# A change to a kernel

A Trainium2 kernel in raw Bass. Each change is traced through the code before it is run; then its result is given, and at the end why.

## The inputs

From the reference program:

~~~python
D_MODEL = 1024
BATCH = 1
SEQ = 1024
DEPTH = 2
DEC_BATCH = 8
DEC_SEQ = 1
PAST_LEN = 256
PAGE_SIZE = 128
N_A_LAYERS = DEPTH // 2
N_B_LAYERS = DEPTH - N_A_LAYERS
HG_HEADS = 8
HG_DK = D_MODEL // HG_HEADS
HG_DV = D_MODEL // HG_HEADS
CHUNK = 64
DA_HEADS = 4
DA_HEAD_DIM = D_MODEL // (2 * DA_HEADS)
Q_BLOCK = 128
N_BUCKETS = 32
MAX_DISTANCE = 128
D_FF = ((-(-8 * D_MODEL // 3)) + 255) // 256 * 256
EPS = 1e-6
kernel_name = 'yoco_hgrn2_diffattn_decode_step'
_drawn_inputs = setup_inputs
def setup_inputs(seed: int = 0) -> dict:
    key = jax.random.key(seed)
    ks = jax.random.split(key, 26)
    n_pages = PAST_LEN // PAGE_SIZE
    n_used = DEC_BATCH * n_pages
    n_pool = n_used + max(1, n_used // 4)
    f32 = jnp.float32
    def nrm(k, shape, scale):
        return jax.random.normal(k, shape, f32) * scale
    def gain(k, shape):
        return 1.0 + 0.02 * jax.random.normal(k, shape, f32)
    kv_shape = (n_pool, PAGE_SIZE, DA_HEADS, 2 * DA_HEAD_DIM)
    page_table = jax.random.permutation(ks[5], n_pool)[:n_used].reshape(DEC_BATCH, n_pages).astype(jnp.int32)
    return {
        'x_prompt': nrm(ks[0], (BATCH, SEQ, D_MODEL), 1.0),
        'x_sample': nrm(ks[1], (DEC_BATCH, DEC_SEQ, D_MODEL), 1.0),
        'cache_k': nrm(ks[2], kv_shape, 1.0),
        'cache_v': nrm(ks[3], kv_shape, 1.0),
        'state_hgrn': nrm(ks[4], (N_A_LAYERS, DEC_BATCH, HG_HEADS, HG_DK, HG_DV), 0.3),
        'page_table': page_table,
        'w_in_a': nrm(ks[6], (N_A_LAYERS, D_MODEL, 4 * D_MODEL), D_MODEL ** -0.5),
        'lower_bound': nrm(ks[7], (N_A_LAYERS + 1, D_MODEL), 0.1),
        'gnorm_a': gain(ks[8], (N_A_LAYERS, D_MODEL)),
        'w_out_a': nrm(ks[9], (N_A_LAYERS, D_MODEL, D_MODEL), D_MODEL ** -0.5),
        'w_q_b': nrm(ks[10], (N_B_LAYERS, D_MODEL, D_MODEL), D_MODEL ** -0.5),
        'lambda_q1': nrm(ks[11], (N_B_LAYERS, DA_HEAD_DIM), 0.1),
        'lambda_k1': nrm(ks[12], (N_B_LAYERS, DA_HEAD_DIM), 0.1),
        'lambda_q2': nrm(ks[13], (N_B_LAYERS, DA_HEAD_DIM), 0.1),
        'lambda_k2': nrm(ks[14], (N_B_LAYERS, DA_HEAD_DIM), 0.1),
        'subln_b': gain(ks[15], (N_B_LAYERS, 2 * DA_HEAD_DIM)),
        'w_out_b': nrm(ks[16], (N_B_LAYERS, D_MODEL, D_MODEL), D_MODEL ** -0.5),
        'kv_norm': gain(ks[17], (D_MODEL,)),
        'w_kv': nrm(ks[18], (D_MODEL, 2 * D_MODEL), D_MODEL ** -0.5),
        'rel_bias': nrm(ks[19], (N_BUCKETS, DA_HEADS), 0.5),
        'norm_mix': gain(ks[20], (DEPTH, D_MODEL)),
        'norm_ffn': gain(ks[21], (DEPTH, D_MODEL)),
        'w_gate_up': nrm(ks[22], (DEPTH, D_MODEL, 2 * D_FF), D_MODEL ** -0.5),
        'w_down': nrm(ks[23], (DEPTH, D_FF, D_MODEL), D_FF ** -0.5),
        'norm_final': gain(ks[24], (D_MODEL,)),
    }
def setup_inputs(seed=0):
    import zlib
    import numpy as np
    out = dict(_drawn_inputs(seed))
    spreads = {}
    factors = {'gnorm_a': 4.17,
     'lambda_q2': 64.0,
     'lambda_k2': 29.721,
     'subln_b': 28.805,
     'kv_norm': 2.875,
     'norm_ffn': 2.76,
     'norm_final': 7.886,
     'lambda_q1': 2.81}
    for name, (base, spread) in spreads.items():
        noise = np.random.default_rng([zlib.crc32(name.encode()), seed]).standard_normal(out[name].shape)
        drawn = base * np.exp(spread * noise) if base else spread * noise
        out[name] = __import__('jax').numpy.asarray(drawn.astype(out[name].dtype))
    for name, factor in factors.items():
        out[name] = (out[name] * factor).astype(out[name].dtype)
    return out
~~~

## The kernel

This version passes the check below. Parts that the changes do not touch are left out, as marked.

~~~python
import math
from contextlib import ExitStack
import numpy as np
import concourse.bass as bass
from concourse import mybir
F32 = mybir.dt.float32
F32R = mybir.dt.float32r
BF16 = mybir.dt.bfloat16
I32 = mybir.dt.int32
U16 = mybir.dt.uint16
ALU = mybir.AluOpType
ACT = mybir.ActivationFunctionType
AX = mybir.AxisListType.X
P = 128
D = 1024
C = D // P
SEQ = 1024
NB = SEQ // P
DEC = 8
T = SEQ + DEC
NT = 3
TS = T // NT
# ... lines 23 to 30 left out
EPS = 1e-6
# ... lines 32 to 51 left out
def build(nc, i, o):
    ctx = ExitStack()
    with ctx:
# ... lines 55 to 64 left out
        X = place("resid", [P, C, T])
        xh_at = cursor[0]
        XH = place("act_hi", [P, C, T], F32R)
        xl_at = cursor[0]
        XL = place("act_lo", [P, C, T], F32R)
        XH32 = at("act_hi_scratch", [P, C, T], F32, xh_at)
        XL32 = at("act_whole", [P, C, T], F32, xl_at)
# ... lines 72 to 76 left out
        RS = place("rstd", [P, T])
        ident = place("ident", [P, P])
        ones = place("ones", [P, P])
        pick = place("pick", [P, 16])
        CT = place("vectors", [P, 80])
        lbv = place("lower_bound_cols", [P, C])
        oml = place("one_minus_lb", [P, C])
        tmp8 = place("tmp8", [P, 3 * C])
        lam = place("lam", [P, 8])
        epst = place("eps_col", [P, 1])
        lnt = place("ln_table", [P, 1])
# ... lines 88 to 92 left out
        frs = place("final_rstd", [P, NB + 1])
# ... lines 94 to 99 left out
        PS = ctx.enter_context(nc.psum_tensor("ps", [P, 8, 512], F32))
        x_spill = nc.dram_tensor("x_spill", (P, C * T), F32, kind="Internal").ap()
# ... lines 102 to 122 stand in the diff
        proj_full = sem("proj_full")
        proj_free = sem("proj_free")
        ffn_down_full = sem("ffn_down_full")
# ... lines 126 to 234 left out
        xs_in = sem("xs_in")
        const_step = sem("const_step")
        consts = sem("consts")
        vec_in = sem("vec_in")
        vec_full = sem("vec_full")
        lam_full = sem("lam_full")
        ys_full = sem("ys_full")
        vec_ready = sem("vec_ready")
        vec_exp = sem("vec_exp")
        vec_step = sem("vec_step")
        chunk_in = [sem(f"chunk_in{c}") for c in range(C)]
        io_full = [sem(f"io_full{s}") for s in range(2)]
        io_copied = [sem(f"io_copied{s}") for s in range(2)]
        y_out = [sem(f"y_out{s}") for s in range(2)]
        OPENED = 1
        def vec(n):
            return CT[:, 8 * n:8 * n + 8]
        G_MIX0, G_MIX1, G_FFN0, G_FFN1, G_KV, G_FIN, G_GN, LB0, LB1 = range(9)
        SUBLN = 72
        def tile(t):
            return slice(t * TS, (t + 1) * TS)
# ... lines 256 to 269 left out
        xs = part("x_stage", [P, NB, D])
        xss = part("x_stage_sample", [DEC, D])
# ... lines 272 to 343 left out
        OR = at("o_rows", [DEC, D], F32, arena + 39936)
        RWS = [at(f"new_rows{s}", [DEC, D], F32, arena + 44032 + s * 4096) for s in range(2)]
        SQF = at("squares_b", [P, 3, SEQ], F32, arena + 52224)
        QR = at("q_rows", [DEC, D], F32, pb_at + 12288)
# ... lines 348 to 358 stand in the diff
            return NORMS.index(ph)
        def whole_before(ph):
            return C * WHOLE.index(ph)
        def hi_before(ph):
            return C * SCALINGS.index(ph)
        def groups_before(ph):
            return 2 * C * NT // 2 * PROJECTIONS.index(ph)
# ... lines 366 to 379 left out
        def rows_b(h, n):
            return () if h == 0 else (LAST_ROWS_B if h == AH - 1 else ROWS_B)[n]
        def fills(table, h, n):
# ... lines 383 to 393 stand in the diff
                sp.wait_ge(w_split, n + OPENED)
                for dst, src in parts:
                    sp.dma_start(dst, src).then_inc(w_staged, 16)
# ... lines 397 to 421 left out
            for b in range(NB):
                sp.dma_start(xs[:, b, :], x_rows[b]).then_inc(chunk_in[b], 16)
            sp.dma_start(xss[:], i["x_sample"].rearrange("b a d -> (b a) d")).then_inc(xs_in, 16)
# ... lines 425 to 455 left out
            def query(b):
                sp.dma_start(QBC[b % 2][:], bass.AP(q_rows.tensor, b * D, [[0, P], [1, D]])).then_inc(dq_in[b % 2], 16)
# ... lines 458 to 494 left out
            for b in range(NB):
                sp.wait_ge(io_copied[0], IO_BEFORE[0] + b + 1)
                sp.wait_ge(io_copied[1], IO_BEFORE[1] + b + 1)
                sp.dma_start(y_rows[b], YT[b][:]).then_inc(y_out[b % 2], 16)
            sp.wait_ge(io_copied[0], IO_BEFORE[0] + NB + 1)
# ... lines 500 to 503 left out
        def _(pool):
            pool.sem_inc(w_split, 1)
            k = [0]
            def step(ins):
                k[0] += 1
                ins.then_inc(const_step, 1)
                pool.wait_ge(const_step, k[0])
            g = nc.gpsimd
            step(g.memset(ident[:], 0.0))
# ... lines 513 to 521 stand in the diff
                step(g.memset(v, 1.0))
                step(g.affine_select(out=v, in_=v, compare_op=ALU.is_ge, fill=0.0, base=0,
                                     pattern=[[-bs, n], [0, half]], channel_multiplier=1))
                step(g.affine_select(out=v, in_=v, compare_op=ALU.is_ge, fill=0.0, base=half - 1,
                                     pattern=[[bs, n], [0, half]], channel_multiplier=-1))
            step(g.memset(dmask[:], 0.0))
            step(g.affine_select(out=dmask[:], in_=dmask[:], compare_op=ALU.not_equal, fill=1.0,
                                 base=0, pattern=[[-1, P]], channel_multiplier=1))
            step(g.memset(SA[:], 0.0))
            g.memset(stat[:], 0.0).then_inc(consts, 1)
# ... lines 532 to 537 stand in the diff
                    pool.wait_ge(norm_acc, (nth("kv") + 1) * (C - 1))
                pool.wait_ge(w_staged, n * 32 + 32)
                if gain is not None:
                    w3 = WST[:].rearrange("p (k n) -> p k n", k=C)
                    for u in range(4):
                        last = g.tensor_tensor(w3[:, 2 * u:2 * u + 2, :], w3[:, 2 * u:2 * u + 2, :],
                                               vec(gain)[:, 2 * u:2 * u + 2].unsqueeze(2).to_broadcast([P, 2, 256]), ALU.mult)
# ... lines 545 to 549 left out
                for part in parts:
                    last = g.tensor_tensor(hi[:, part], WST[:, part], ones[:, 0:1].to_broadcast([P, quarter]), ALU.mult)
# ... lines 552 to 560 left out
            def hg_decay(h):
                pool.wait_ge(hg_f_ready, h + 1)
                pool.wait_ge(s0_in, h * 16 + 16)
                g.tensor_tensor(S0[:], S0[:], F[:, SEQ:T].unsqueeze(2).to_broadcast([P, DEC, P]), ALU.mult).then_inc(hg_s0f, 1)
# ... lines 565 to 578 left out
        def _(pe):
# ... lines 580 to 592 left out
            def norm_sum(ph):
                pe.wait_ge(norm_acc, (nth(ph) + 1) * (C - 1))
                pe.matmul(PS[:, 6, :], ones[:], RS[:, 0:512], start=True, stop=True)
                pe.matmul(PS[:, 7, :], ones[:], RS[:, 512:SEQ], start=True, stop=True).then_inc(late_ss_full, 1)
            def norm_sum_sample(ph):
                pe.wait_ge(late_ln, 2 * LATE.index(ph) + 1)
                pe.matmul(PS[:, 6, 0:DEC], ones[:], RS[:, SEQ:T], start=True, stop=True).then_inc(late_ss_full, 1)
            def first_slab(ph, slot, signal, before, outs=2, sums_at=None, banks_after=None):
                wh = WH[slot][:].rearrange("p (k m n) -> p k m n", k=C, m=2)
                wl = WL[slot][:].rearrange("p (k m n) -> p k m n", k=C, m=2)
                for k in range(C):
                    pe.wait_ge(operand_split, hi_before(ph) + k + 1)
                    for m in range(outs):
                        for t in range(NT):
                            if k == 0 and banks_after:
                                pe.wait_ge(banks_after[0], banks_after[1] + 3 * m + t)
                            last = split_product(PS[:, 3 * m + t, 0:TS], wh[:, k, m, :], wl[:, k, m, :],
                                                 XH[:, k, tile(t)], XL[:, k, tile(t)], k == 0, k == C - 1)
# ... lines 611 to 615 left out
                        norm_sum(ph)
                    elif sums_at and k == sums_at + 1:
                        norm_sum_sample(ph)
# ... lines 619 to 629 stand in the diff
                    pe.wait_ge(w_split, n + 1 + OPENED)
                    if first and ph == "f0":
                        first_slab("ffn0", slot, ffn_gu_full, (proj_full, 24 + OPENED), sums_at=3, banks_after=(proj_free, 25))
                        return
                    if first:
                        pe.wait_ge(wob_free, 24)
                        pe.wait_ge(d_act, D_ACT["ss"])
                        first_slab("ffn1", slot, ffn_gu_full, None, sums_at=2)
                        return
                    for m in range(2):
                        for t in range(NT):
# ... lines 641 to 671 left out
                down(NPAIR - 1, (NPAIR - 1) % 2, (n0 + 3 * NPAIR - 1) % 2, n0 + 3 * NPAIR - 1,
                     (ffn_down_full, F * 12 + 24 * (NPAIR - 1) + OPENED))
            pe.sem_inc(ffn_down_free, 2)
# ... lines 675 to 700 stand in the diff
                group(s, m, t, t).then_inc(hg_full, 1)
                if m == 0 and t == 0:
                    retire(hg_full, idx)
# ... lines 704 to 706 left out
            def hg_norm(h):
                pe.wait_ge(hg_osq, h + 1)
                pe.wait_ge(hg_state_ready, (h + 1) * NB)
                for t in range(NT):
                    last = pe.matmul(PS[:, 5 + t, 0:TS], ones[:], RS[:, tile(t)], start=True, stop=True)
# ... lines 712 to 1033 left out
            def wob_group(w):
# ... lines 1035 to 1040 left out
                pe.wait_ge(operand_split, hi_before("wob") + C)
                if t == 2:
                    pe.wait_ge(d_dve, D_DVE["split"])
# ... lines 1044 to 1075 left out
            def fin_turn(b):
                for u in range(2):
                    if b >= 2:
                        pe.wait_ge(io_copied[u], IO_BEFORE[u] + b - 1)
                    for c in range(4):
                        last = pe.transpose(PS[:, 4 + 2 * u + b % 2, c * P:(c + 1) * P],
# ... lines 1082 to 1088 stand in the diff
                last = pe.matmul(dst, SQ[:, (C - 1) % SQN, span], ones[:, 0:1], start=False, stop=True)
            last.then_inc(fin_ss_full, 1)
            pe.wait_ge(fin_ready, C)
            for b in range(NB):
                fin_turn(b)
            for u in range(2):
                for c in range(4):
                    last = pe.transpose(PS[0:DEC, u, c * P:(c + 1) * P], XL32[:, 4 * u + c, SEQ:T], ident[:])
            last.then_inc(ys_full, 1)
        @block.scalar
        def _(act):
# ... lines 1100 to 1104 left out
                    ("lambda_k1", 75, 1), ("lambda_q2", 76, 1), ("lambda_k2", 77, 1)]
            for name, r, n in rows:
                src = bass.AP(i[name].tensor, 0, [[P, n], [1, P]])
# ... lines 1108 to 1138 stand in the diff
                a.activation(RS[:, 0:SEQ], PS[:, 6:8, :].rearrange("p u n -> p (u n)"), ACT.Ln, bias=epst[:],
                             scale=1.0 / D).then_inc(late_ln, 1)
                act.wait_ge(late_ss_full, 2 * LATE.index(ph) + 2)
                a.activation(RS[:, SEQ:T], PS[:, 6, 0:DEC], ACT.Ln, bias=epst[:], scale=1.0 / D).then_inc(late_ln, 1)
                act.wait_ge(late_ln, 2 * LATE.index(ph) + 2)
                a.activation(RS[:], RS[:], ACT.Exp, scale=-0.5).then_inc(late_rs, 1)
            def square(ph, m):
                if m >= SQN:
                    act.wait_ge(norm_acc, nth(ph) * (C - 1) + 1)
                a.activation(SQ[:, m % SQN, :], X[:, m, :], ACT.Square).then_inc(norm_sq, 1)
            def finish_projection(ph, norm_ph, gain):
                for m in range(C):
# ... lines 1151 to 1153 left out
                    a.activation(XH[:, m, :], X[:, m, :], ACT.Copy, scale=vec(gain)[:, m:m + 1]).then_inc(hi_ready, 1)
                    square(norm_ph, m)
            def finish_last():
                for m in range(C):
                    act.wait_ge(ffn_down_free, m * 3 + (2 * NPAIR * 12 + 24 * (NPAIR - 1) + 5))
                    square("fin", m)
                    a.activation(XL32[:, m, :], X[:, m, :], ACT.Copy, scale=vec(G_FIN)[:, m:m + 1]).then_inc(fin_ready, 1)
            def finish_first():
                for m in range(C):
                    act.wait_ge(ffn_down_free, m * 3 + (24 * (NPAIR - 1) + 5))
                    act.dma_start(x_spill[:, m * T:(m + 1) * T], X[:, m, :]).then_inc(x_spilled, 16)
                    a.copy(XH[:, m, :], X[:, m, :]).then_inc(hi_ready, 1)
                    square("kv", m)
            def split_hi(ph):
# ... lines 1168 to 1175 stand in the diff
                r, t = q // 3, q % 3
                if t == 0:
                    if r == 0 and h > 1:
# ... lines 1179 to 1190 left out
                a.activation(dst[:, tile(t)], PS[:, t, 0:TS], func).then_inc(hg_free, 1)
            def hg_gates(h):
                act.wait_ge(hg_free, h * 12 + 12)
                a.activation(F[:], F[:], ACT.Identity, scale=oml[:, h:h + 1], bias=lbv[:, h:h + 1]).then_inc(hg_f_ready, 1)
# ... lines 1195 to 1198 left out
                a.activation(K[h % 2][:], F[:], ACT.Identity, scale=-1.0, bias=ones[:, 0:1]).then_inc(hg_k_ready, 1)
            rs3 = RS[:].rearrange("p (t n) -> p t n", t=NT)
            def hg_rstd(h):
                act.wait_ge(hg_on_full, h + 1)
                a.activation(rs3, PS[:, 5:8, 0:TS], ACT.Ln, bias=epst[:], scale=1.0 / P).then_inc(hg_oln, 1)
                act.wait_ge(hg_oln, h + 1)
                a.activation(RS[:], RS[:], ACT.Exp, scale=-0.5).then_inc(hg_ors, 1)
# ... lines 1206 to 1208 left out
            def woa_hi(c, src):
                a.copy(XH[:, c, :], src).then_inc(hi_ready, 1)
            def hg_head(h, more):
                if not more:
                    act.wait_ge(hg_o_out, 16 * EARLY)
                    for c in range(EARLY):
                        act.dma_start(XL32[:, c, :], o_spill[:, c * T:(c + 1) * T]).then_inc(chunk_in[c], 16)
# ... lines 1216 to 1223 left out
                for u in range(2):
                    act.wait_ge(hg_vt_full, h * 2 + u + 1)
                    a.copy(VT[:, 4 * u:4 * u + 4, :], PS[:, 5 + u, :].rearrange("p (b n) -> p b n", b=4)).then_inc(hg_vt_ready, 1)
# ... lines 1227 to 1232 left out
                if not more:
                    for c in range(EARLY):
                        act.wait_ge(chunk_in[c], 32)
                        woa_hi(c, XL32[:, c, :])
                    act.wait_ge(hg_o_out, 16 * (EARLY + 1))
                    act.dma_start(XL32[:, EARLY, :], o_spill[:, EARLY * T:(EARLY + 1) * T]).then_inc(chunk_in[EARLY], 16)
# ... lines 1239 to 1241 left out
                for u in range(2):
                    act.wait_ge(hg_kst_full, h * 2 + u + 1)
                    a.copy(HKT[:, 4 * u:4 * u + 4, :], PS[:, 5 + u, :].rearrange("p (b n) -> p b n", b=4)).then_inc(hg_kst_ready, 1)
# ... lines 1245 to 1336 left out
            def at_exps(i):
                n = i % NB
                act.wait_ge(at_max, i + 1)
                for e in range(2):
                    last = a.activation(PB[:, i % 2 + e, 0:(n + 1) * P], PB[:, i % 2 + e, 0:(n + 1) * P], ACT.Exp,
                                        bias=stat[:, i % 2, e:e + 1], accum_out=stat[:, i % 2, 2 + e:3 + e])
# ... lines 1343 to 1351 left out
            def at_square(i):
# ... lines 1353 to 1355 left out
                a.activation(OSQ[:].rearrange("p (c n) -> p c n", c=2), QA[:, 2 * h:2 * h + 2, n * P:(n + 1) * P], ACT.Square,
                             scale=1.0 / 16, accum_out=ms[:, n:n + 1]).then_inc(at_ms, 1)
# ... lines 1358 to 1432 left out
            a.copy(DB[:], PS[0:64, 4, 0:PAST + 1]).then_inc(d_act, 1)
# ... lines 1434 to 1436 left out
            for c in (6, 7):
                a.copy(XH[:, c, EARLY_ROWS * P:SEQ], QA[:, c, EARLY_ROWS * P:SEQ]).then_inc(late_hi, 1)
            act.wait_ge(d_dve, D_DVE["max"])
            a.activation(DLG[:], DLG[:], ACT.Exp, bias=DST[:, 0:1], accum_out=DST[:, 1:2]).then_inc(d_act, 1)
# ... lines 1441 to 1444 left out
            a.copy(DAN[:], PS[:, 6, 0:64]).then_inc(d_act, 1)
            for s in range(2):
                act.wait_ge(new_turned, s + 1)
                a.copy(RWS[s][:].rearrange("p (u n) -> p u n", u=2), PS[0:DEC, 5:7, :]).then_inc(new_rows, 1)
            act.wait_ge(pv_full, DEC)
            a.copy(OR[:].rearrange("p (u n) -> p u n", u=2), PS[0:DEC, 3:5, :]).then_inc(d_act, 1)
            act.wait_ge(d_dve, D_DVE["o"])
            a.activation(DSQ[:], DO[:], ACT.Square).then_inc(d_act, 1)
            act.wait_ge(d_pe, D_PE["ss_full"])
            a.copy(DSQ[:].rearrange("p c b -> p (c b)"), PS[:, 3, 0:64]).then_inc(d_act, 1)
            act.wait_ge(d_dve, D_DVE["ss_sum"])
            a.activation(DRS[:], DRS[:], ACT.Ln, bias=epst[:], scale=1.0 / 256).then_inc(d_act, 1)
            act.wait_ge(d_act, D_ACT["rstd"])
            a.activation(DRS[:], DRS[:], ACT.Exp, scale=-0.5).then_inc(d_act, 1)
            act.wait_ge(d_dve, D_DVE["scaled"])
            a.copy(XH[:, :, SEQ:T], DG[:]).then_inc(d_act, 1)
# ... lines 1461 to 1464 left out
            for j in range(C):
                act.wait_ge(wob_free, 16 + j + 1)
                if j > 3:
                    act.wait_ge(norm_acc, nth("ffn1") * (C - 1) + j - 3)
                dst = SQF[:, (j - 1) % 3, :] if j else PS[:, 6:8, :].rearrange("p u n -> p (u n)")
                a.activation(dst, X[:, (j + 4) % C, 0:SEQ], ACT.Square).then_inc(norm_sq, 1)
            a.activation(SQS[:], X[:, :, SEQ:T], ACT.Square).then_inc(d_act, 1)
            for m in range(C):
                a.activation(XH[:, m, :], X[:, m, :], ACT.Copy, scale=vec(G_FFN1)[:, m:m + 1]).then_inc(hi_ready, 1)
# ... lines 1474 to 1479 left out
            a.activation(frs[0:DEC, NB:NB + 1], PS[0:DEC, 3, NB:NB + 1], ACT.Ln, bias=epst[0:DEC, :], scale=1.0 / D).then_inc(fin_ln, 1)
            act.wait_ge(fin_ln, 1)
            a.activation(frs[:, 0:NB], frs[:, 0:NB], ACT.Exp, scale=-0.5)
            a.activation(frs[0:DEC, NB:NB + 1], frs[0:DEC, NB:NB + 1], ACT.Exp, scale=-0.5).then_inc(fin_rs, 1)
            act.wait_ge(fin_rs, 1)
            for b in range(NB):
                act.wait_ge(io_full[0], IO_BEFORE[0] + b + 1)
                a.activation(YT[b][:, 0:512], PS[:, 4 + b % 2, :], ACT.Copy, scale=frs[:, b:b + 1]).then_inc(io_copied[0], 1)
            act.wait_ge(ys_full, 1)
            a.activation(YS[:], PS[0:DEC, 0:2, :].rearrange("p u n -> p (u n)"), ACT.Copy, scale=frs[0:DEC, NB:NB + 1]).then_inc(io_copied[0], 1)
        @block.vector
        def _(dve):
            v = nc.vector
            for signal in (at_logits, at_ot, pg_scored):
                dve.sem_inc(signal, 1)
            k = [0]
            def step(ins):
# ... lines 1497 to 1502 stand in the diff
            v.tensor_tensor(lam[:, 7:8], CT[:, 76:77], CT[:, 77:78], ALU.mult).then_inc(vec_ready, 1)
            step(v.tensor_scalar(lam[:, 4:6], CT[:, SUBLN:SUBLN + 2], 1.0 - LAM_INIT, None, ALU.mult))
# ... lines 1505 to 1548 stand in the diff
                v.tensor_tensor(XL[:, c, :], src, XH[:, c, :], ALU.subtract).then_inc(operand_split, 1)
            def out_add(first, count, full, free):
                for g in range(first, first + count):
                    m, t = g // 3, g % 3
                    dve.wait_ge(full, g + 1)
                    v.tensor_tensor(X[:, m, tile(t)], X[:, m, tile(t)], PS[:, t, 0:TS], ALU.add).then_inc(free, 1)
            def operand_rest(norm_ph, gain, m):
                dve.wait_ge(hi_ready, hi_before(norm_ph) + m + 1)
                v.scalar_tensor_tensor(out=XL[:, m, :], in0=X[:, m, :], scalar=vec(gain)[:, m:m + 1], in1=XH[:, m, :],
                                       op0=ALU.mult, op1=ALU.subtract).then_inc(operand_split, 1)
            def finish_projection(ph, norm_ph, gain):
                base = groups_before(ph)
                for m in range(C):
                    for t in range(NT):
                        q = NT * m + t
                        dve.wait_ge(proj_full, base + q + 1 + OPENED)
                        v.tensor_tensor(X[:, m, tile(t)], X[:, m, tile(t)], PS[:, q % 6, 0:TS], ALU.add).then_inc(proj_free, 1)
                    if 1 <= m < EARLY:
                        operand_rest(norm_ph, gain, m - 1)
                    if m in (3, 5):
                        sum_square(norm_ph, m // 2)
                for m in range(EARLY - 1, C):
# ... lines 1571 to 1577 stand in the diff
                                       op0=ALU.mult, op1=ALU.mult).then_inc(hg_on, 1)
            def hg_pairs(ap, l):
                return ap.rearrange("p (n u m) -> p n u m", u=2, m=LEVELS[l] // 2)
            def hg_totals(h, l):
                fine = TOT[l] if l else F
                n = SEQ >> (l + 1)
                pair = fine[:, 0:2 * n].rearrange("p (n u) -> p n u", u=2)
# ... lines 1585 to 1587 left out
                v.tensor_tensor(TOT[l + 1][:], pair[:, :, 0], pair[:, :, 1], ALU.mult).then_inc(hg_tot, 1)
            def hg_spread(h, l):
                half, n = LEVELS[l] // 2, SEQ // LEVELS[l]
                fine = TOT[l] if l else F
                tot = fine[:, 0:2 * n].rearrange("p (n u) -> p n u", u=2)
                q, k = hg_pairs(Q[h % 2][:, 0:SEQ], l)[:, :, 1, :], hg_pairs(K[h % 2][:, 0:SEQ], l)[:, :, 0, :]
# ... lines 1594 to 1597 left out
                v.tensor_tensor(k, k, tot[:, :, 1:2].to_broadcast([P, n, half]), ALU.mult).then_inc(hg_spread_done, 1)
# ... lines 1599 to 1605 left out
            def hg_sample(h, b):
                dve.wait_ge(hg_vb_full, h + 1)
                dve.wait_ge(hg_s0f, h + 1)
                v.scalar_tensor_tensor(out=S0[:, b, :], in0=PS[:, 5 + b // 4, (b % 4) * P:(b % 4 + 1) * P],
                                       scalar=K[h % 2][:, SEQ + b:SEQ + b + 1], in1=S0[:, b, :], op0=ALU.mult,
                                       op1=ALU.add).then_inc(hg_s1_ready, 1)
            def hg_state(h, c):
                kv = PS[:, 5 + c // 4, (c % 4) * P:(c % 4 + 1) * P]
                if c == 0:
# ... lines 1615 to 1617 left out
                    v.tensor_copy(ST[:, 0, :], kv).then_inc(hg_state_ready, 1)
                else:
                    dve.wait_ge(hg_tot, (h + 1) * NL)
                    dve.wait_ge(hg_state_ready, h * NB + c)
                    v.scalar_tensor_tensor(out=ST[:, c, :], in0=ST[:, c - 1, :], scalar=TOT[NL][:, c:c + 1], in1=kv,
                                           op0=ALU.mult, op1=ALU.add).then_inc(hg_state_ready, 1)
# ... lines 1624 to 1627 left out
            def hg_head(h, last=False):
# ... lines 1629 to 1631 left out
                v.tensor_tensor(Q[h % 2][:, 0:SEQ], Q[h % 2][:, 0:SEQ], F[:, 0:SEQ], ALU.mult).then_inc(hg_qp_ready, 1)
# ... lines 1633 to 1870 left out
            def wob_add(w):
# ... lines 1872 to 1874 left out
                dve.wait_ge(chunk_in[m], 48 if m < C - 1 else 32)
                v.tensor_tensor(X[:, m, cols], X[:, m, cols], PS[:, w % 3, 0:cols.stop - cols.start], ALU.add).then_inc(wob_free, 1)
# ... lines 1877 to 1879 left out
            dve.wait_ge(d_act, D_ACT["bias"])
            step(v.scalar_tensor_tensor(out=DLG[:], in0=PS[0:64, 3, 0:PAST + 1], scalar=SCALE, in1=DB[:],
                                        op0=ALU.mult, op1=ALU.add))
            v.tensor_reduce(DST[:, 0:1], DLG[:], AX, ALU.max, negate=True).then_inc(d_dve, 1)
# ... lines 1884 to 1887 left out
            v.tensor_scalar(DDG[:], ident[0:64, 0:64], DLG[:, PAST:PAST + 1], None, ALU.mult).then_inc(d_dve, 1)
            wob_add(0)
            for c in (6, 7):
                dve.wait_ge(late_hi, c - 5)
                v.tensor_tensor(XL[:, c, EARLY_ROWS * P:SEQ], QA[:, c, EARLY_ROWS * P:SEQ], XH[:, c, EARLY_ROWS * P:SEQ],
                                ALU.subtract).then_inc(late_split, 1)
# ... lines 1894 to 1896 left out
            v.tensor_tensor(DANS[:], DAN[:, 0:32], DAN[:, 32:64], ALU.add).then_inc(d_dve, 1)
# ... lines 1898 to 1908 left out
            v.tensor_tensor(DO[:].rearrange("p c b -> p (c b)"), DT1[:].rearrange("p c b -> p (c b)"), PS[:, 7, 0:64],
                            ALU.add).then_inc(d_dve, 1)
            wob_add(12)
            dve.wait_ge(d_act, D_ACT["ss"])
            v.tensor_tensor(DRS[:], rows(DSQ[:], 0), rows(DSQ[:], 1), ALU.add).then_inc(d_dve, 1)
            wob_add(13)
            dve.wait_ge(d_act, D_ACT["rstd"] + 1)
            for c in range(2):
                last = v.scalar_tensor_tensor(out=rows(DG[:], c), in0=rows(DO[:], c), scalar=lam[:, 4 + c:5 + c],
                                              in1=DRS[:], op0=ALU.mult, op1=ALU.mult)
            last.then_inc(d_dve, 1)
            dve.wait_ge(d_act, D_ACT["hi"])
            v.tensor_tensor(XL[:, :, SEQ:T], DG[:], XH[:, :, SEQ:T], ALU.subtract).then_inc(d_dve, 1)
            wob_add(14)
# ... lines 1923 to 1929 stand in the diff
                wob_add(16 + j)
                if j > 1:
                    sum_prompt(j - 1)
            dve.wait_ge(d_act, D_ACT["squares"])
            v.tensor_reduce(RS[:, SEQ:T], SQS[:].rearrange("p c b -> p b c"), AX, ALU.add)
            sum_prompt(C - 1)
            for m in range(C):
                operand_rest("ffn1", G_FFN1, m)
            dve.wait_ge(late_rs, LATE.index("ffn1") + 1)
            ffn("f1")
            dve.wait_ge(fin_rs, 1)
            for b in range(NB):
                dve.wait_ge(io_full[1], IO_BEFORE[1] + b + 1)
                v.tensor_scalar(YT[b][:, 512:1024], PS[:, 6 + b % 2, :], frs[:, b:b + 1], None, ALU.mult).then_inc(io_copied[1], 1)
# ... lines 1944 to 1951 left out
def kernel(**inputs):
# ... lines 1953 to 1955 left out
    arrays, ins, outs = {}, {}, {}
    for name in _INS:
        arrays[f"in_{name}"] = a = np.ascontiguousarray(inputs[name])
        ins[name] = nc.dram_tensor(f"in_{name}", a.shape, mybir.dt.from_np(a.dtype), kind="ExternalInput").ap()
    arrays["in_distance_onehots"] = a = distance_onehots()
    ins["distance_onehots"] = nc.dram_tensor("in_distance_onehots", a.shape, F32, kind="ExternalInput").ap()
    for name, shape in _OUTS:
        outs[name] = nc.dram_tensor(f"out_{name}", shape, F32, kind="ExternalOutput").ap()
# ... lines 1964 to 1966 left out
~~~

## The check

Each version is built for the chip and then run in the instruction-level simulator with its race detector on. The run must end, and the outputs must be finite and agree with the reference within bounds. A version can fail by a data race, a semaphore race, a deadlock, NaN or inf, wrong values, a read of memory that it has not written, or a refusal by the build. The simulator fills memory that was never written with NaN and refuses most reads of bytes that still belong to an earlier tile. The race detector takes semaphore waits and drains, with what follows from them, as order. Queue order serves between TensorE's matmuls and transposes, except in the row-tile case below; on another engine it does not order a compute instruction's write after an earlier compute instruction's read, whatever the distance. It also counts as data races, when nothing orders them, two engines on one PSUM bank and 32-partition quadrant, reads included; two matmuls from different row tiles of one tiling mode into one bank and quadrant; and two Pool instructions in which different Q7 cores both read or both write the same 16 partitions, the cores being counted from each operand's start partition. A wait on an engine's compute instruction covers its earlier compute instructions. Most reads of SBUF or PSUM bytes last written under another tensor's name are refused, padding included.

## Change 1, to the kernel above

~~~diff
--- before.py
+++ after.py
@@ -102,21 +102,21 @@
         o_spill = nc.dram_tensor("o_spill", (P, C * T), F32, kind="Internal").ap()
         q_rows = nc.dram_tensor("q_sample_rows", (DEC, D), F32, kind="Internal").ap()
         dist_rows = nc.dram_tensor("dist_rows", (AH, 384), F32, kind="Internal").ap()
-        IO_BEFORE = (NB + 1, NB)
+        IO_BEFORE = (NB + 1, 0)
         def sem(name):
             return ctx.enter_context(nc.semaphore(name))
         w_hi = sem("w_hi")
         w_scaled = sem("w_scaled")
-        phase_done = sem("phase_done")
         w_split = sem("w_split")
         w_staged = sem("w_staged")
         w_used = sem("w_used")
+        x_squared = sem("x_squared")
+        x_diag = sem("x_diag")
+        lb_ready = sem("lb_ready")
         norm_ss_full = sem("norm_ss_full")
         operand_split = sem("operand_split")
         whole_ready = sem("whole_ready")
         norm_sq = sem("norm_sq")
-        norm_ln = sem("norm_ln")
-        norm_rs = sem("norm_rs")
         hi_ready = sem("hi_ready")
         x_spilled = sem("x_spilled")
         norm_acc = sem("norm_acc")
@@ -348,11 +348,9 @@
         YT = [at(f"y_rows{b}", [P, D], F32, arena + b * D * 4) for b in range(NB)]
         YS = at("y_rows_sample", [DEC, D], F32, arena + NB * D * 4)
         block = ctx.enter_context(nc.Block())
-        PHASES = ["loaded"]
-        NORMS = ["mix0", "ffn0", "kv", "ffn1", "fin"]
+        NORMS = ["ffn0", "kv", "ffn1", "fin"]
         SCALINGS = ["mix0", "woa", "ffn0", "kv", "wob", "ffn1"]
         WHOLE = ["mix0"]
-        OLD = ["mix0"]
         LATE = ["ffn0", "kv", "ffn1"]
         PROJECTIONS = ["woa"]
         def nth(ph):
@@ -383,11 +381,6 @@
             return [12 * h + r for r in table[n] if 12 * h + r < 12 * AH]
         def block_span(b):
             return slice(b * P, T if b == NB - 1 else (b + 1) * P)
-        def phases_through(name):
-            return 3 * (PHASES.index(name) + 1)
-        def barrier(eng, name):
-            eng.drain().then_inc(phase_done, 1)
-            eng.wait_ge(phase_done, phases_through(name))
         @block.sync
         def _(sp):
             def slab(n, parts):
@@ -513,9 +506,9 @@
             step(g.affine_select(out=ident[:], in_=ident[:], compare_op=ALU.not_equal, fill=1.0, base=0,
                                  pattern=[[-1, P]], channel_multiplier=1))
             step(g.memset(ones[:], 1.0))
+            g.memset(epst[:], EPS).then_inc(consts, 1)
             step(g.memset(pick[:], 0.0))
             step(g.memset(pick[:, 7:8], 1.0))
-            step(g.memset(epst[:], EPS))
             for l, bs in enumerate(LEVELS):
                 half, n = bs // 2, P // bs
                 v = lmask[l][:].rearrange("p (n h) -> p n h", h=half)
@@ -532,6 +525,8 @@
             def split(n, cols=SLAB, gain=None):
                 s = n % 2
                 hi, lo = (WHX[n - S_WOB - 4], WLX[n - S_WOB - 4]) if S_WOB + 4 <= n < S_F1 else (WH[s], WL[s])
+                if n == 1:
+                    pool.wait_ge(operand_split, C)
                 if n in (S_F0 + 1, S_Q + 1, S_F1 + 1):
                     pool.wait_ge(operand_split, hi_before("ffn0" if n < S_Q else "kv" if n < S_F1 else "ffn1") + C)
                 if n == S_Q + 1:
@@ -619,11 +614,6 @@
             def retire(signal, done):
                 pe.wait_ge(signal, done)
                 pe.sem_inc(w_used, 1)
-            def norm(ph, squares):
-                pe.wait_ge(norm_acc, (nth(ph) + 1) * (C - 1))
-                for t in range(NT):
-                    last = pe.matmul(PS[:, t, 0:TS], ones[:], squares[:, 0, tile(t)], start=True, stop=True)
-                last.then_inc(norm_ss_full, 1)
             def ffn(ph, n0):
                 F = 0 if ph == "f0" else 2 * NPAIR
                 def gate_up(c, slot, n, downs, first=False):
@@ -675,26 +665,29 @@
             pe.sem_inc(proj_free, 6)
             pe.sem_inc(w_used, 1)
             pe.wait_ge(consts, 1)
+            for b in range(NB):
+                pe.wait_ge(chunk_in[b], 16)
+                if b > 2:
+                    pe.wait_ge(io_copied[0], b - 2)
+                for c in range(C):
+                    last = pe.transpose(PS[:, 2 * (b % 3) + c // 4, c % 4 * P:(c % 4 + 1) * P], xs[:, b, c * P:(c + 1) * P], ident[:])
+                last.then_inc(io_full[0], 1)
             pe.wait_ge(vec_in, 16 * 11)
             pe.transpose(PS[:, 7, 0:78], RS[0:78, 0:P], ident[0:78, 0:78]).then_inc(vec_full, 1)
-            for b in range(NB):
-                pe.wait_ge(chunk_in[b], 16)
-                for u in range(2):
-                    q = 2 * b + u
-                    if b:
-                        pe.wait_ge(io_copied[u], b)
-                    for c in range(4):
-                        last = pe.transpose(PS[:, q % 2, c * P:(c + 1) * P], xs[:, b, (4 * u + c) * P:(4 * u + c + 1) * P], ident[:])
-                    last.then_inc(io_full[u], 1)
             pe.wait_ge(xs_in, 16)
-            pe.wait_ge(io_copied[0], NB)
+            pe.wait_ge(io_copied[0], 6)
             for c in range(C):
-                last = pe.transpose(PS[:, 0, c * DEC:(c + 1) * DEC], xss[:, c * P:(c + 1) * P], ident[0:DEC, 0:DEC])
+                last = pe.transpose(PS[:, 4, c * DEC:(c + 1) * DEC], xss[:, c * P:(c + 1) * P], ident[0:DEC, 0:DEC])
             last.then_inc(io_full[0], 1)
             pe.wait_ge(vec_ready, 1)
-            pe.matmul(PS[:, 6, 0:2], ones[:], lam[:, 6:8], start=True, stop=True).then_inc(lam_full, 1)
-            barrier(pe, "loaded")
-            norm("mix0", XL32)
+            pe.matmul(PS[:, 5, 0:2], ones[:], lam[:, 6:8], start=True, stop=True).then_inc(lam_full, 1)
+            for b in range(NB):
+                pe.wait_ge(x_diag, b + 1)
+                pe.matmul(PS[:, 6 + b // 4, b % 4 * P:(b % 4 + 1) * P], ones[:], XL32[:, C - 1, b * P:(b + 1) * P],
+                          start=True, stop=True)
+            pe.wait_ge(x_diag, NB + 1)
+            pe.matmul(PS[:, 4, 0:DEC], ones[0:DEC, :], XL32[0:DEC, C - 1, SEQ:T], start=True, stop=True).then_inc(norm_ss_full, 1)
+            pe.wait_ge(consts, 2)
             def hg_group(n_slab, s, m, t, idx):
                 pe.wait_ge(w_split, n_slab + 1 + OPENED)
                 pe.wait_ge(hg_free, idx + 1)
@@ -1082,7 +1075,7 @@
                                             XL32[:, 4 * u + c, b * P:(b + 1) * P], ident[:])
                     last.then_inc(io_full[u], 1)
             pe.wait_ge(norm_acc, (nth("fin") + 1) * (C - 1) - 1)
-            pe.wait_ge(norm_sq, NB + 4 * C)
+            pe.wait_ge(norm_sq, 4 * C)
             for b in range(NB + 1):
                 dst, span = PS[0:P if b < NB else DEC, 3, b:b + 1], slice(b * P, min(T, (b + 1) * P))
                 pe.matmul(dst, RS[:, span], ones[:, 0:1], start=True, stop=False)
@@ -1108,31 +1101,24 @@
                 act.dma_start(RS[r:r + n, 0:P], src).then_inc(vec_in, 16)
             act.dma_start(PT[:], bass.AP(i["page_table"].tensor, 0, [[DEC * NPG, 1], [1, DEC * NPG]])).then_inc(pt_in, 16)
             act.dma_start(c31[:], bass.AP(i["rel_bias"].tensor, (NBUCKET - 1) * AH, [[0, P], [1, AH]])).then_inc(c31_in, 16)
-            def square_block(b):
-                act.wait_ge(io_copied[0], b + 1 + (b == NB - 1))
-                act.wait_ge(io_copied[1], b + 1)
-                a.activation(XH32[:, :, block_span(b)], X[:, :, block_span(b)], ACT.Square).then_inc(norm_sq, 1)
+            act.wait_ge(consts, 1)
+            a.activation(lnt[:], epst[:], ACT.Ln)
             for b in range(NB):
-                act.wait_ge(io_full[0], b + 1)
-                a.copy(X[:, 0:4, b * P:(b + 1) * P], PS[:, 0, :].rearrange("p (c n) -> p c n", c=4)).then_inc(io_copied[0], 1)
-                if b:
-                    square_block(b - 1)
-            act.wait_ge(io_full[0], NB + 1)
-            a.copy(X[:, :, SEQ:T], PS[:, 0, 0:64].rearrange("p (c n) -> p c n", c=C)).then_inc(io_copied[0], 1)
-            square_block(NB - 1)
+                act.wait_ge(chunk_in[b], 16)
+                a.activation(XH32[:, b, 0:SEQ], xs[:, b, :], ACT.Square, accum_out=frs[:, b:b + 1]).then_inc(x_squared, 1)
+            act.wait_ge(xs_in, 16)
+            a.activation(XH32[0:DEC, 0, 0:SEQ], xss[:], ACT.Square, accum_out=frs[0:DEC, NB:NB + 1]).then_inc(x_squared, 1)
+            act.wait_ge(x_squared, NB + 1)
+            a.activation(frs[:, 0:NB], frs[:, 0:NB], ACT.Ln, bias=epst[:], scale=1.0 / D)
+            a.activation(frs[0:DEC, NB:NB + 1], frs[0:DEC, NB:NB + 1], ACT.Ln, bias=epst[0:DEC, :], scale=1.0 / D).then_inc(x_squared, 1)
+            act.wait_ge(x_squared, NB + 2)
+            a.activation(frs[:, 0:NB], frs[:, 0:NB], ACT.Exp, scale=-0.5)
+            a.activation(frs[0:DEC, NB:NB + 1], frs[0:DEC, NB:NB + 1], ACT.Exp, scale=-0.5).then_inc(x_squared, 1)
             act.wait_ge(vec_ready, 2)
             a.activation(tmp8[:, 0:8], tmp8[:, 0:8], ACT.Exp)
             a.activation(tmp8[:, 16:24], tmp8[:, 16:24], ACT.Exp).then_inc(vec_exp, 1)
             act.wait_ge(lam_full, 1)
-            a.activation(lam[:, 0:2], PS[:, 6, 0:2], ACT.Exp).then_inc(vec_exp, 1)
-            barrier(act, "loaded")
-            def norm(ph):
-                a.activation(lnt[:], epst[:], ACT.Ln)
-                act.wait_ge(norm_ss_full, OLD.index(ph) + 1)
-                rs3 = RS[:].rearrange("p (t n) -> p t n", t=NT)
-                a.activation(rs3, PS[:, 0:NT, 0:TS], ACT.Ln, bias=epst[:], scale=1.0 / D).then_inc(norm_ln, 1)
-                act.wait_ge(norm_ln, OLD.index(ph) + 1)
-                a.activation(RS[:], RS[:], ACT.Exp, scale=-0.5).then_inc(norm_rs, 1)
+            a.activation(lam[:, 0:2], PS[:, 5, 0:2], ACT.Exp).then_inc(vec_exp, 1)
             def late_norm(ph):
                 a.activation(lnt[:], epst[:], ACT.Ln)
                 act.wait_ge(late_ss_full, 2 * LATE.index(ph) + 1)
@@ -1168,8 +1154,9 @@
                 for c in range(C):
                     act.wait_ge(whole_ready, whole_before(ph) + c + 1)
                     a.copy(XH[:, c, :], XL32[:, c, :]).then_inc(hi_ready, 1)
-            norm("mix0")
             split_hi("mix0")
+            act.wait_ge(consts, 2)
+            act.wait_ge(lb_ready, 1)
             state_in = i["state_hgrn"][0].rearrange("b h k v -> h k b v")
             state_out = o["new_state_sample"][0].rearrange("b h k v -> h k b v")
             def hg_evacuate(h, q):
@@ -1497,6 +1484,11 @@
                 k[0] += 1
                 ins.then_inc(vec_step, 1)
                 dve.wait_ge(vec_step, k[0])
+            for b in range(NB):
+                dve.wait_ge(io_full[0], b + 1)
+                pair = 2 * (b % 3)
+                v.tensor_copy(X[:, :, b * P:(b + 1) * P],
+                              PS[:, pair:pair + 2, :].rearrange("p u (c n) -> p (u c) n", n=P)).then_inc(io_copied[0], 1)
             dve.wait_ge(vec_full, 1)
             step(v.tensor_copy(CT[:, 0:78], PS[:, 7, 0:78]))
             v.tensor_tensor(lam[:, 6:7], CT[:, 74:75], CT[:, 75:76], ALU.mult)
@@ -1505,44 +1497,40 @@
             step(v.tensor_tensor(tmp8[:, 8:16], vec(LB0), vec(LB1), ALU.max))
             v.tensor_tensor(tmp8[:, 0:8], vec(LB0), tmp8[:, 8:16], ALU.subtract)
             v.tensor_tensor(tmp8[:, 16:24], vec(LB1), tmp8[:, 8:16], ALU.subtract).then_inc(vec_ready, 1)
-            def sum_block(b):
-                dve.wait_ge(norm_sq, b + 1)
-                ins = v.tensor_reduce(XL32[:, 0, block_span(b)], XH32[:, :, block_span(b)].rearrange("p c n -> p n c"), AX, ALU.add)
-                if b:
-                    ins.then_inc(norm_acc, 1)
+            dve.wait_ge(io_full[0], NB + 1)
+            v.tensor_copy(X[:, :, SEQ:T], PS[:, 4, 0:64].rearrange("p (c n) -> p c n", c=C)).then_inc(io_copied[0], 1)
+            dve.wait_ge(x_squared, NB + 3)
             for b in range(NB):
-                dve.wait_ge(io_full[1], b + 1)
-                v.tensor_copy(X[:, 4:8, b * P:(b + 1) * P], PS[:, 1, :].rearrange("p (c n) -> p c n", c=4)).then_inc(io_copied[1], 1)
-                if b > 1:
-                    sum_block(b - 2)
-            sum_block(NB - 2)
-            sum_block(NB - 1)
+                v.tensor_scalar(XL32[:, C - 1, b * P:(b + 1) * P], ident[:], frs[:, b:b + 1], None, ALU.mult).then_inc(x_diag, 1)
+            v.tensor_scalar(XL32[0:DEC, C - 1, SEQ:T], ident[0:DEC, 0:DEC], frs[0:DEC, NB:NB + 1], None, ALU.mult).then_inc(x_diag, 1)
+            dve.wait_ge(io_copied[0], NB + 1)
+            dve.wait_ge(norm_ss_full, 1)
+            step(v.tensor_tensor(XL32[:, :, SEQ:T], X[:, :, SEQ:T], vec(G_MIX0).unsqueeze(2).to_broadcast([P, C, DEC]), ALU.mult))
+            step(v.tensor_tensor(XL32[:, :, SEQ:T], XL32[:, :, SEQ:T], PS[:, 4, 0:DEC].unsqueeze(1).to_broadcast([P, C, DEC]),
+                                 ALU.mult))
+            factor = PS[:, 6:8, :].rearrange("p u n -> p (u n)")
+            def mix_rest(c):
+                dve.wait_ge(hi_ready, c + 1)
+                v.tensor_tensor(XL[:, c, :], XL32[:, c, :], XH[:, c, :], ALU.subtract).then_inc(operand_split, 1)
+            for c in range(C):
+                v.scalar_tensor_tensor(out=XL32[:, c, 0:SEQ], in0=factor, scalar=vec(G_MIX0)[:, c:c + 1], in1=X[:, c, 0:SEQ],
+                                       op0=ALU.mult, op1=ALU.mult).then_inc(whole_ready, 1)
+                if c:
+                    mix_rest(c - 1)
+            mix_rest(C - 1)
             dve.wait_ge(vec_exp, 1)
             step(v.tensor_tensor(tmp8[:, 8:16], tmp8[:, 0:8], tmp8[:, 16:24], ALU.add))
             step(v.reciprocal(tmp8[:, 8:16], tmp8[:, 8:16]))
             step(v.tensor_tensor(lbv[:], tmp8[:, 0:8], tmp8[:, 8:16], ALU.mult))
-            step(v.tensor_scalar(oml[:], lbv[:], -1.0, 1.0, ALU.mult, ALU.add))
+            v.tensor_scalar(oml[:], lbv[:], -1.0, 1.0, ALU.mult, ALU.add).then_inc(lb_ready, 1)
             dve.wait_ge(vec_exp, 2)
             step(v.tensor_tensor(lam[:, 2:3], lam[:, 0:1], lam[:, 1:2], ALU.subtract))
             step(v.tensor_scalar(lam[:, 3:4], lam[:, 2:3], -1.0, -LAM_INIT, ALU.mult, ALU.add))
-            barrier(dve, "loaded")
-            def scale_split(ph, gain, split=True):
-                def rest(c):
-                    dve.wait_ge(hi_ready, hi_before(ph) + c + 1)
-                    v.tensor_tensor(XL[:, c, :], XL32[:, c, :], XH[:, c, :], ALU.subtract).then_inc(operand_split, 1)
-                for c in range(C):
-                    v.scalar_tensor_tensor(out=XL32[:, c, :], in0=X[:, c, :], scalar=vec(gain)[:, c:c + 1], in1=RS[:],
-                                           op0=ALU.mult, op1=ALU.mult).then_inc(whole_ready, 1)
-                    if c and split:
-                        rest(c - 1)
-                if split:
-                    rest(C - 1)
-            def norm(ph, gain, split=True):
-                dve.wait_ge(norm_rs, OLD.index(ph) + 1)
-                scale_split(ph, gain, split)
+            dve.wait_ge(consts, 2)
             def sum_square(ph, c):
-                dve.wait_ge(norm_sq, NB + (nth(ph) - 1) * C + c + 1)
-                dve.wait_ge(norm_acc, nth(ph) * (C - 1) + c - 1)
+                dve.wait_ge(norm_sq, nth(ph) * C + c + 1)
+                if nth(ph) or c > 1:
+                    dve.wait_ge(norm_acc, nth(ph) * (C - 1) + c - 1)
                 v.tensor_tensor(RS[:], SQ[:, 0, :] if c == 1 else RS[:], SQ[:, c % SQN, :], ALU.add).then_inc(norm_acc, 1)
             def out_rest(ph, c, src):
                 dve.wait_ge(hi_ready, hi_before(ph) + c + 1)
@@ -1571,7 +1559,6 @@
                     operand_rest(norm_ph, gain, m)
                 for m in range(3, C):
                     sum_square(norm_ph, m)
-            norm("mix0", G_MIX0)
             def hg_norm(h):
                 dve.wait_ge(hg_ors, h + 1)
                 v.scalar_tensor_tensor(out=O[:], in0=O[:], scalar=vec(G_GN)[:, h:h + 1], in1=RS[:],
@@ -1923,7 +1910,7 @@
             wob_add(15)
             total = PS[:, 6:8, :].rearrange("p u n -> p (u n)")
             def sum_prompt(c):
-                dve.wait_ge(norm_sq, NB + (nth("ffn1") - 1) * C + c + 1)
+                dve.wait_ge(norm_sq, nth("ffn1") * C + c + 1)
                 dve.wait_ge(norm_acc, nth("ffn1") * (C - 1) + c - 1)
                 v.tensor_tensor(total if c + 1 < C else RS[:, 0:SEQ], total, SQF[:, (c - 1) % 3, :], ALU.add).then_inc(norm_acc, 1)
             for j in range(C):
~~~

### Trace

1. Hunks in order.
 - `IO_BEFORE` becomes `(9, 0)`. Semaphores `phase_done`, `norm_ln`, `norm_rs` go; `x_squared`, `x_diag`, `lb_ready` come.
 - `NORMS` loses "mix0"; `PHASES`, `OLD` and the barrier helpers go.
 - Pool: the `epst` memset moves up and increments `consts`, so the `stat` memset makes it 2. Slab 1 waits `operand_split` 8.
 - PE: x transposes rotate over bank pairs 0-1, 2-3, 4-5. The sample goes to bank 4, lam to bank 5, diagonal sums to banks 6, 7 and 4.
 - PE, end: `norm_sq` goes from NB+4C to 4C.
 - ACT: squares of `xs` go into `XH32` with sums in `frs`, then Ln and Exp; the PSUM copies go.
 - DVE: all x copies, diagonals in `XL32[:, 7]`, the scaling from PSUM, `lb_ready`; the `norm_sq` and `norm_acc` counts shift.

2. `consts`. Does a wait for 1 cover `ident` and `ones`? Both are written under `step`, whose wait completes before `g.memset(epst[:], EPS).then_inc(consts, 1)`. Could the `stat` memset give the first increment? `step(g.memset(pick[:], 0.0))` waits on a later Pool instruction, which covers the epst memset, so the order is fixed. PE, ACT and DVE each wait `consts` 2 before the head work. ACT reads `epst` only after 1. Closed.

3. x transposes. Block 0 uses banks 0,1; block 1 uses 2,3; block 2 uses 4,5. Block 3 waits `io_copied[0]` 1, so block 0 has left banks 0,1. Block 7 takes 2,3 and waits 5, the copy of block 4. DVE copies block b after `io_full[0]` b+1. No bank is shared by a DVE read and a PE write.
 The view `PS[:, pair:pair + 2, :]` as `(u c) n` has steps 512 and 128, which merge into eight chunks of 128. That matches `c // 4`, `c % 4 * P`, and the destination is [128, 8, 128].

4. Banks 7, 4 and 5 afterwards. The vector transpose goes to unused bank 7. The sample waits `io_copied[0]` 6: block 5, the last user of banks 4,5, has been copied. lam in bank 5 has the same cover, and ACT reads bank 5 while PE is in 6, 7 and 4.
 The matmuls for b=4..7 write bank 7 after DVE's `step(v.tensor_copy(CT...))`, since `x_diag` 1 follows it. The last matmul rewrites bank 4 after `x_diag` 9, which is later on DVE than the sample copy out of bank 4. Does `start=True` on each 128-column piece damage its neighbours? The Trainium skill's PSUM page says that first_mm clears bits over the bank, not data, and nothing accumulates here. Closed.

5. Counts of `x_squared`. Eight blocks and the sample give 9 = NB+1, the Ln pair 10, the Exp pair 11. ACT waits 9 before Ln and 10 before Exp; DVE waits 11. The first instruction of each pair has no increment, but a wait on the second covers it. `frs` columns are fully written before they are read: 128 rows for 0..7, rows 0..7 for column 8, and each reader takes exactly those rows.
 The row input is `xs`, which both PE and ACT gate on `chunk_in[b]` 16, and `xss` on `xs_in`.

6. Is the scratch safe? The sample square writes `XH32[0:8, 0, 0:1024]` over the output of block 0 with no wait on `x_squared` between. Both are writes by ACT, whose queue is strict FIFO by the skill. The stated race rule singles out a write after an earlier read, and no read of this scratch exists. The rule's treatment of two writes is not spelled out, so a small residue stays. The later `XH` copies follow `x_squared` 9 and write whole rows 0:T, so `XH` reads see bytes under their own name.

7. Diagonal values. `ident` times `frs[:, b]` has token b*128+p on the diagonal. `ones` transposed times it gives that rstd on all 128 partitions, at column b*128+p of banks 6,7. The sample uses eight rows and gives [128, 8]. DVE's `ident` read is covered by `io_full[0]`, behind PE's `consts` wait. Operands are F32 throughout, and the matmuls write PSUM.
 Each DVE instruction has only one PSUM tensor: `in0=factor` with X from SBUF, or XL32 with bank 4.

8. Overwriting the diagonals. The sample product rewrites `XL32[:, :, SEQ:T]` after `norm_ss_full` 1; that increment is on PE's last matmul, so all nine diagonal reads are done. Its second, in-place, factor is separated by `step`. The DVE read of X is behind `io_copied[0]` 9, all of them DVE increments. For c=0..7, `whole_ready` c+1 releases ACT's copy, `hi_ready` c+1 releases `mix_rest(c)`; ACT has then read `XL32[:, c]` and the DVE write is ordered through it. `XL` is then written under its own name. `operand_split` ends at 8.

9. Deadlock? DVE needs eight `io_full`, and PE gives them needing only loads, `consts` and DVE copies. DVE then gives `vec_ready` 1 and 2. PE's sample transpose precedes its `vec_ready` wait; DVE's `io_full[0]` 9 wait needs it. ACT's squares and logs need only loads and `consts`, before its `vec_ready` wait. DVE's diagonals, PE's sums, DVE's `whole_ready` and ACT's `split_hi` follow. `lam_full` needs `vec_ready` 1 only. ACT waits `lb_ready` after `split_hi`, and DVE gives it after `mix_rest(7)`, which needs only `hi_ready` 8. Pool's slab 1 wait is on `operand_split` 8; that chain needs no slab. `consts` 2 precedes the splits. No cycle.

10. What did the barrier order? ACT's `oml` and `lbv` reads are behind `lb_ready`: `lbv` is stepped, `oml` carries the increment. DVE's rewrite of `tmp8[:, 8:16]` follows `vec_exp` 1. The lam[:, 3] write is stepped on DVE. `CT` reads by ACT follow DVE work. PE read `RS[0:78]` before `vec_full`, and the later RS writers come after that chain. ACT is a new reader of `xs`; anything ordered behind `lb_ready`, `hi_ready` or `operand_split` 8 follows those reads, slab 1 on Pool included. The placement of `xs` rests on left-out lines.

11. Shifted counts. Mix0 used to give NB=8 to `norm_sq` and 7 to `norm_acc`. The new index of ffn0 is 0: c=1 waits `norm_sq` 2, c=7 waits 8. Ffn1 is 2: c=7 waits 24. Fin is 3: total 32 = 4C. `norm_acc` for fin is 4*7-1 = 27 at its early wait. The c=1 wait for 0 is skipped for ffn0 alone; its RS write follows `proj_full`, downstream of the last head's readers. In `square`, `nth*(C-1)+1` shifts by itself.

12. `IO_BEFORE`. `io_full[1]` and `io_copied[1]` now get nothing at load, so base 0 fits. `io_full[0]` gets 9 and `io_copied[0]` gets 9, so base 9 stands. In the final turns, b=2 waits `io_copied[1]` 1 and `io_copied[0]` 10. The early increments are DVE's and the late ones ACT's, far apart and ordered.

13. Weighing. No fault is found in the printed lines. The riskiest new access is DVE overwriting the diagonals in `XL32[:, 7]` that PE reads, closed by `dve.wait_ge(norm_ss_full, 1)`. What remains open is ACT's unwaited second scratch write and unseen users of the `xs` bytes. The forecast is a pass.

Verdict before the run: it passes the check (chance of passing: 83 in 100).

### Result

The version failed with a data race.

~~~text
RaceCondition: Single-core race (core 0)
WRITE(act_hi_scratch_52) without proper synchronization with prior op WRITE(act_hi_scratch_52) which is Activation instruction #15, but this WRITE is only synchronized with Activation instructions through #0.
Prior Instruction I-21313 : ACT Activation wait:S[chunk_in0]>=16 out=[dt.float32@act_hi_scratch_52_set:[[8256, 128], [1, 1024]], dt.float32@final_rstd_75_set:[[9, 128], [1, 1]]] in=[dt.float32@x_stage_80_set:[[8192, 128], [1, 1024]], 0, 1, 0] func=ActivationFunctionType.Square  update:S[x_squared]++1
Current Instruction I-21329 : ACT Activation wait:S[xs_in]>=16 out=[dt.float32@act_hi_scratch_52_set:[[8256, 8], [1, 1024]], dt.float32@final_rstd_75_set+8:[[9, 8], [1, 1]]] in=[dt.float32@x_stage_sample_81_set:[[1024, 8], [1, 1024]], 0, 1, 0] func=ActivationFunctionType.Square  update:S[x_squared]++1
~~~

## Trying a fix

The message says that one ACT write of `act_hi_scratch` follows another with no synchronization. Its prior op is instruction #15, the block 0 square: `[1, 1024]` on 128 partitions, gated on `chunk_in0`, incrementing `x_squared`. The current one is the sample square on 8 partitions, gated on `xs_in`. Change 1 added both, and `XH32[0:DEC, 0, 0:SEQ]` lies inside `XH32[:, b, 0:SEQ]` at b=0. Step 6 names this pair but relies on the queue. The waits on loads order nothing on ACT, hence "through #0", and `act.wait_ge(x_squared, NB + 1)` comes only afterwards. If both squares keep their destinations and their order, the repair must put completion of block 0's square before the sample square. All eight 1024-column rows serve as scratch, so a wait on `x_squared` NB is the smallest cure. The later Ln and Exp rewrites of `frs` already have waits.

~~~diff
--- before.py
+++ after.py
@@ -1108,4 +1108,5 @@
                 a.activation(XH32[:, b, 0:SEQ], xs[:, b, :], ACT.Square, accum_out=frs[:, b:b + 1]).then_inc(x_squared, 1)
             act.wait_ge(xs_in, 16)
+            act.wait_ge(x_squared, NB)
             a.activation(XH32[0:DEC, 0, 0:SEQ], xss[:], ACT.Square, accum_out=frs[0:DEC, NB:NB + 1]).then_inc(x_squared, 1)
             act.wait_ge(x_squared, NB + 1)
~~~

The eight block squares give exactly NB increments before the wait, so it can be met, and the sample's increment comes after it. Both the scratch overlap and its order are then explicit. The later counts 9, 10 and 11 stay, and no memory or semaphore is added. The main risk is a second fault that the early stop hid, likely around the bytes of `xs` once the load barrier is gone, or in the shifted norm counts. Chance of passing: 83 in 100.

The patched version passed the check.

The run confirms that the wait ends the reported race and that no second fault shows in the check; the patched version was not run on a chip. The patch ends the reported race and keeps the change, but it puts the sample square after all eight block squares, seven of which write other bytes. By the reasoning on the chip below, no value depends on the wait: it serves the check's rule. "a wait on `x_squared` NB is the smallest cure" is false: a count of 1 covers block 0's square, the only overlapping write. Moving the sample's output to another row of `XH32` would not help, since the eight block squares use columns 0 to 1023 of all eight rows.

## Why change 1 failed

The rule comes from the check, where waits and drains are order: two ACT writes to the same bytes need an order that rests on one of these, even several squares apart. Before the change, `square_block` wrote disjoint columns through `block_span`, the sample's within the last block.

On a chip this pair looks harmless (not run). The squares are scratch that nothing reads, the sums go to different `frs` columns, and the later `XH` copies come after `x_squared` waits.

The trace in hindsight. Step 6 found the exact pair and let it pass. It wrote "Both are writes by ACT, whose queue is strict FIFO by the skill" and took issue order for cover, although the checker counts waits and drains. It then read the sentence on a write after an earlier read as if it might exempt two writes. That sentence gives a case where queue order fails; for two compute instructions on the same bytes, the check's text grants queue order only between TensorE's matmuls and transposes, except in the row-tile case. The absence of a reader settles whether a value is harmed, not whether the checker objects.

Step 13 kept this as a residue but ranked the diagonal overwrite above it, which `norm_ss_full` does close. "No fault is found in the printed lines" was therefore false. The recounted semaphore values in steps 5, 11 and 12 hold, and they stay valid in the patched version, whose added wait increments nothing.

To carry over. When a change lets several instructions of one engine other than TensorE write to shared scratch, such as the discarded elementwise output of ACT `accum_out` instructions, compare every pair of destinations. Where two overlap, this checker needs a wait that covers the earlier one's completion, or a drain, before the later one, even if nobody reads the bytes.
